# A change to a kernel

A Trainium2 kernel in raw Bass. Each change is traced through the code before it is run; then its result is given, and at the end why.

## The inputs

From the reference program:

~~~python
D_MODEL = 1024
BATCH = 1
SEQ = 128
DEPTH = 2
DEC_BATCH = 1
DEC_SEQ = 256
PAST_LEN = 128
GRID_W = 64
GROUP_W = D_MODEL // 4
HEAD_DIM = 64
MIX_W = 4 * GROUP_W
CONV_W = GROUP_W
MLA_HEADS = GROUP_W // HEAD_DIM
MLA_NOPE = HEAD_DIM
MLA_ROPE = HEAD_DIM // 2
MLA_V = HEAD_DIM
Q_LORA = D_MODEL // 4
KV_LORA = D_MODEL // 8
RET_HEADS = GROUP_W // HEAD_DIM
RET_DK = HEAD_DIM
RET_DV = HEAD_DIM
RET_CHUNK = 64
POOL_WINDOWS = (2, 4, 8, 16)
POOL_GROUPS = 4
POOL_CH = GROUP_W // POOL_GROUPS
PEER_HEADS = 8
PEER_N_KEYS = 128
PEER_EXPERTS = PEER_N_KEYS * PEER_N_KEYS
PEER_TOPK = 16
PEER_QDIM = 128
PEER_HALF = PEER_QDIM // 2
ROPE_BASE = 10000.0
AXIS_PAIRS = MLA_ROPE // 4
Q_BLOCK = 128
TOKEN_BLOCK = 128
EPS = 1e-6
OFF_MLA = 3 * CONV_W
OFF_RET = OFF_MLA + Q_LORA + KV_LORA + MLA_ROPE
OFF_POOL = OFF_RET + 4 * GROUP_W
IN_COLS = OFF_POOL + GROUP_W
kernel_name = 'hybrid_diffusion_prefix_step'
~~~

The reference program's inputs, by name, type and shape:

~~~text
x_prompt: float32 [1, 128, 1024]
x_sample: float32 [1, 256, 1024]
cache_mla_ckv: float32 [1, 2, 128, 128]
cache_mla_krope: float32 [1, 2, 128, 32]
state_ret: float32 [1, 2, 2, 4, 64, 64]
c: float32 [1, 1024]
c_ctx: float32 [1024]
w_mod: float32 [2, 1024, 6144]
b_mod: float32 [2, 6144]
norm1: float32 [2, 1024]
norm2: float32 [2, 1024]
w_in: float32 [2, 1024, 2464]
conv_w: float32 [2, 3, 256]
mla_q_norm: float32 [2, 256]
mla_w_uq: float32 [2, 256, 4, 96]
mla_kv_norm: float32 [2, 128]
mla_w_uk: float32 [2, 128, 4, 64]
mla_w_uv: float32 [2, 128, 4, 64]
ret_decay_logit: float32 [2, 2, 4]
pool_w: float32 [2, 4, 64, 64]
pool_scale: float32 [2, 256]
w_out: float32 [2, 1024, 1024]
peer_w_q: float32 [2, 1024, 1024]
peer_subkeys: float32 [2, 8, 2, 128, 64]
peer_u: float32 [2, 16384, 1024]
peer_v: float32 [2, 16384, 1024]
norm_f: float32 [1024]
~~~

## The kernel

This version passes the check below. Parts that the changes do not touch are left out, as marked.

~~~python
from contextlib import ExitStack
import numpy as np
import concourse.bass as bass
from concourse import mybir
F32 = mybir.dt.float32
U32 = mybir.dt.uint32
ALU = mybir.AluOpType
ACT = mybir.ActivationFunctionType
AX = mybir.AxisListType.X
P = 128
D = 1024
DC = D // P
DEPTH = 2
SEQ = 128
DEC = 256
# ... lines 16 to 18 left out
HEADS = GROUP_W // HD
# ... lines 20 to 22 left out
KV_LORA = D // 8
# ... lines 24 to 32 left out
PEER_H = 8
# ... lines 34 to 36 left out
PICKS = PEER_H * TOPK
LOWEST = -3.0e38
G = 4
U_SLOTS = G + 2
V_SLOTS = G + 2
# ... lines 42 to 47 left out
FIRST_BLOCKS = 5
# ... lines 49 to 51 left out
TILES = [[0], [1, 2], [3], [4, 5]]
STREAM = [0, 1, 0, 1]
LAYER = [0, 0, 1, 1]
M_OF = [0, 1, 1, 2, 3, 3]
XBUF = [0, 1, 2, 0, 1, 2]
PROJ = [[0], [1, 2], [4, 3], [5]]
# ... lines 58 to 63 left out
    got = [("zm", t) for t in ts] + [("wide", m, "conv", t) for t in ts]
# ... lines 65 to 74 left out
def beats(stage):
# ... lines 76 to 91 left out
        got = [(4, []), (3, [("xnT", *a, b) for b in range(2)])]
# ... lines 93 to 102 left out
    ts, nt = TILES[m], len(TILES[m])
# ... lines 104 to 106 left out
        got = [(3, [])] * nt
# ... lines 108 to 117 left out
    if kind == "ret":
        got = [(1, [("inn", m, 0, i) for i in range(nt)])]
        for h in range(HEADS):
            got.append((2, [("inn", m, h + 1, i) for i in range(nt) if h + 1 < HEADS] + [("oh", m, h)]))
# ... lines 122 to 125 left out
    if kind == "pool":
        return [(3, [("pl", m, b) for b in range(2)]), (2, [("plo", m, b) for b in range(2)])]
# ... lines 128 to 133 stand in the diff
    got = [(w, 0.0) for w, _ in beats(stage)]
    n = len(got)
# ... lines 136 to 141 left out
    if kind == "decay":
        return [(0.0, 7.0)]
    if kind == "ln":
        got[0] = (0.0, 2.4)
    elif kind == "finish":
        got = [(0.0, 4.2)] + [(0.0, 3.5)] * (n - 1)
    elif kind == "out":
        got = [got[0]] + [(w, 1.4) for w, _ in got[1:]]
    elif kind in ("mla", "conv", "ret"):
        ts, nt, s = TILES[a[0]], len(TILES[a[0]]), STREAM[a[0]]
# ... lines 152 to 170 left out
        got = [(p + HANDOVER_US, v + HANDOVER_US) for p, v in got]
# ... lines 172 to 174 left out
def weight_blocks(stage):
# ... lines 176 to 178 left out
    elif kind == "in":
        m = a[0]
        last = PROJ[m][-1]
        yield ("w_in", LAYER[m], [(OFF_MLA, LAT)], ("zm", last))
        yield ("w_in", LAYER[m], [(0, 512)], ("wide", m, "conv", last))
        yield ("w_in", LAYER[m], [(512, GROUP_W), (OFF_POOL, GROUP_W)], ("wide", m, "mixed", last))
        yield ("w_in", LAYER[m], [(OFF_RET, 512)], ("wide", m, "qk", last))
        yield ("w_in", LAYER[m], [(OFF_RET + 512, 512)], ("rvg", last))
    elif kind == "out":
        for b in range(2):
# ... lines 189 to 195 stand in the diff
        yield ("cond", 0)
    elif kind == "logs":
        yield from [("abs_logit", 0), ("log1p", 0), ("decay_log", 0)]
    elif kind == "modrow":
        yield ("mrow", tuple(a))
    elif kind == "modscale":
        yield ("mods", tuple(a))
    elif kind == "keys":
        yield ("sk", a[0])
    elif kind == "decay":
        yield from (("decay_arg", (a[0], h)) for h in range(HEADS))
        yield from (("decay_exp", (a[0], h)) for h in range(HEADS))
        yield from (("decay_col", (a[0], i)) for i in range(2 * HEADS))
    elif kind == "rms":
        yield ("sumsq", ("ln", 1, a[0]))
        yield ("std", ("ln", 1, a[0]))
        yield ("rms", a[0])
# ... lines 213 to 261 left out
            yield ("y_pool", (a[0], p))
    elif kind == "out":
# ... lines 264 to 269 stand in the diff
    elif kind == "topk":
        yield from [("gate_arg", tuple(a)), ("gate_exp", tuple(a)), ("picked", tuple(a))]
# ... lines 272 to 278 left out
def mod_stages(l, js):
    return [(kind, l, j) for j in js for kind in ("modrow", "modcol")]
def woven(names, stages):
    left = {key: [(stage, i) for i in range(len(beats(stage)))] for key, stage in stages.items()}
    return [left[name].pop(0) for name in names.split()]
def mixers(m):
    one = "mla ret mla ret mla ret mla ret mla ret ret mla ret conv mla mla ret mla pool ret mla pool"
    two = "mla ret mla ret mla mla ret mla ret mla mla ret mla mla mla mla conv mla ret mla pool mla ret mla ret mla pool mla ret mla"
    return woven(one if len(TILES[m]) == 1 else two, {"mla": ("mla", m), "conv": ("conv", m), "ret": ("ret", m), "pool": ("pool", m)})
def queries(m):
    ts = TILES[m]
    if len(ts) == 1:
# ... lines 291 to 297 stand in the diff
    got = [(("score", t), 0)]
    for g in range(halves):
        got += [(("topk", t, g), i) for i in range(len(beats(("topk", t, g))))]
# ... lines 301 to 303 left out
def schedule():
    def beats_of(stages):
        return [(w, (stage, i)) for stage in stages for i, (w, _) in enumerate(beats(stage))]
    def side_by_side(stages, others):
        main, side = [(beats(stage)[i][0], (stage, i)) for stage, i in stages], beats_of(others)
        total, n, at, got = sum(w for w, _ in main), len(side), 0, []
        for w, beat in main:
            got.append(beat)
            at += w
            while side and n - len(side) < n * at / total:
                got.append(side.pop(0)[1])
        return got + [beat for _, beat in side]
    def plain(stages):
        return [beat for _, beat in beats_of(stages)]
    def along(t, work):
        work = [(loads(stage)[i], (stage, i)) for stage, i in work]
        def deal(level):
            gaps, left = [[] for _ in range(NG)], list(work)
            for i in range(1, NG - TAIL):
                pe = dve = 0.0
                while left:
# ... lines 325 to 328 left out
                    gaps[i].append(left.pop(0)[1])
            return None if left else gaps
        level = shares(0.0, 0.0)[0]
        while deal(level) is None:
            level += 0.1
        got = []
        for i, gap in enumerate(deal(level)):
            got += gap + [("groups", t, i, i + 1)]
        return got
    ln_0 = [beat for _, beat in beats_of([("ln", 1, 0)])]
# ... lines 339 to 350 stand in the diff
    beside = [beat for _, beat in beats_of([("ln", 1, 1), ("ln", 1, 2)])]
    beside += picking[:GATE_BEAT] + project[:IN_HEAD // 2] + picking[GATE_BEAT:] + project[IN_HEAD // 2:IN_HEAD]
    picking = plain([("topk", 0, 1)])
# ... lines 354 to 357 left out
    order += beside
    order += along(0, late + mixers(1) + queries(1) + search(1, 1, 1) + plain(mod_stages(0, range(10, 12)) + [("gatey", 0)]))
    order += along(1, plain([("finish", 0)] + choose(1)[2:] + choose(2) + mod_stages(1, range(12))
                            + [("modscale", 1, 1), ("modscale", 1, 2), ("keys", 1), ("decay", 1), ("gatey", 1)]))
    order += along(2, plain([("finish", 1), ("ln", 1, 4), ("ln", 1, 3), ("in", 2)]) + mixers(2) + queries(2) + search(2, 3, 2)
                   + plain([("gatey", 2)]))
    order += along(3, plain([("finish", 2), ("ln", 1, 5), ("in", 3)]) + mixers(3) + queries(3) + search(3, 4, 1) + plain([("gatey", 3)]))
    order += along(4, plain([("finish", 3)] + choose(4)[2:] + choose(5) + [("gatey", 4)]))
    order += along(5, plain([("finish", 4), ("gatey", 5)]))
    order += [beat for _, beat in beats_of([("finish", 5)])]
# ... lines 368 to 390 left out
def plan():
    ring, taken = 6, 2
    order = schedule()
    bank, place, blocks, value, total = {}, {}, [], {}, {}
    uses, at, size = [0] * ring, 0, ring
    for what, i, *_ in order:
        if what == "groups":
            if size == ring:
                size, at = ring - taken, 0
            continue
        for key in beats(what)[i][1]:
            bank[key] = (at, uses[at])
            place[key] = len(place)
            uses[at] += 1
            at = (at + 1) % size
# ... lines 406 to 410 left out
    blocks.sort(key=lambda b: place[b[3]])
    return ring, taken, uses, order, bank, blocks, value
# ... lines 413 to 426 stand in the diff
        def sem(name):
            return ctx.enter_context(nc.semaphore(name))
        ident = sb("ident", [P, P])
# ... lines 430 to 434 left out
        VC = 68
        cols = sb("cols", [P, VC + 96])
        cond = sb("cond", [P, 2 * DC + 30])
        pair_sum = sb("pair_sum", [P, 2])
        log_decay = sb("log_decay", [P, 16])
        kvn = sb("kvn", [P, KV_LORA])
# ... lines 441 to 449 left out
        decay = sb("decay", [P, HEADS, 3 * P])
# ... lines 451 to 453 left out
        hT = sb("hT", [P, DC, DEC])
        yT = hT
        xn = sb("xn", [P, D])
        wring = sb("wring", [P, WSLOTS, DC, 512])
# ... lines 458 to 464 left out
        at = [0]
# ... lines 466 to 479 left out
        at[0] = 0
# ... lines 481 to 490 left out
        assert at[0] <= 6144, at[0]
        rel = s_sb[:, 1024:1024 + 6 * P].rearrange("p (r n) -> p r n", r=2)
        vec_rows = scratch[0:96, 0:2 * P].rearrange("p (r n) -> p r n", r=2)
        qpT = sb("qpT", [P, PEER_H, DEC])
        shared = qpT[:, :, :].rearrange("p h n -> p (h n)")
# ... lines 496 to 499 left out
        stat = sb("stat", [P, 64])
        inn = shared[:, 0:4 * DEC].rearrange("p (h i n) -> p h i n", h=2, i=2)
# ... lines 502 to 507 stand in the diff
        vbuf = sb("vbuf", [P, V_SLOTS, D])
        dot = sb("dot", [P, G])
# ... lines 510 to 514 left out
        psum = [ctx.enter_context(nc.psum_tensor(f"bank{i}", [P, 512], F32)) for i in range(RING - TAKEN)]
# ... lines 516 to 518 left out
        bank_filled = [sem(f"bank_filled{i}") for i in range(RING)]
        bank_free = [sem(f"bank_free{i}") for i in range(RING)]
# ... lines 521 to 543 left out
        lat_ready = sem("lat_ready")
# ... lines 545 to 560 left out
        gate_ready = sem("gate_ready")
        mixed_ready = sem("mixed_ready")
# ... lines 563 to 568 stand in the diff
        picked_ready = sem("picked_ready")
        y_taken = sem("y_taken")
        updated_ready = sem("updated_ready")
# ... lines 572 to 584 stand in the diff
        dve_done = sem("dve_done")
        act_done = sem("act_done")
# ... lines 587 to 597 left out
        def slot(*key):
            return BANK[key][0]
        def use(*key):
            return BANK[key][1] + 1
        def nth(name, key):
            return VALUE[name, key]
        def beat_of(i, stage, running, body, *args):
            if i == 0:
                running[stage] = body(*args)
            if running[stage] is None:
                assert len(beats(stage)) == 1, stage
            else:
                assert next(running[stage], "over") is None, stage
                if i == len(beats(stage)) - 1:
# ... lines 612 to 614 left out
        def tok(m, t):
            return TILES[m].index(t), slice(P * POS[t], P * POS[t] + P)
# ... lines 617 to 622 stand in the diff
        SMALL.append((iota16[:, :], c["iota16"].partition_broadcast(P)))
        SMALL.append((pos3[:, :, :], c["pos3"]))
        SMALL.append((cs[:, :, :, :], c["rope"]))
        SMALL.append((band[:, :, :, :], c["band"]))
        SMALL.append((edge[:, :, :, :], c["edge"]))
# ... lines 628 to 634 stand in the diff
                     (ctx_ckv[:, :], a["cache_mla_ckv"][0, l]), (ctx_kr[:, :], kr_dram[0, l])]
            for g in range(2):
                half = slice(HD * g, HD * g + HD)
                loads.append((w_pool[half, :, :], a["pool_w"][l, g:4:2].rearrange("q i o -> i q o")))
                for r in range(2):
# ... lines 640 to 645 stand in the diff
        ROWS = [(0, 8, a["c_ctx"].rearrange("(k p) -> k p", p=P)), (8, 8, a["c"][0].rearrange("(k p) -> k p", p=P)),
                (16, 16, a["norm1"].rearrange("l (k p) -> (l k) p", p=P)),
# ... lines 648 to 655 left out
        def _(sp):
            for r0, n, src in ROWS:
                sp.dma_start(vec_rows[r0:r0 + n, 0, :], src).then_inc(rows_landed, 16)
# ... lines 659 to 671 stand in the diff
                weight(n)
            sp.dma_start(x[:, 0, :], a["x_prompt"][0]).then_inc(x_landed[0], 16)
            for n in range(WSLOTS, FIRST_BLOCKS):
                weight(n)
# ... lines 676 to 681 stand in the diff
                if stage == "groups" or i:
                    continue
                if stage == ("keys", 1):
                    sp.wait_ge(picked_ready, nth("picked", (2, 1)))
                    sp.wait_ge(mixed_ready, nth("mixed", TILES[1][-1]))
                    layer_constants(1)
                if stage == ("finish", 3):
                    sp.wait_ge(y_conv_ready, nth("y_conv", 3))
                    sp.dma_start(normf, a["norm_f"].partition_broadcast(P)).then_inc(normf_landed, 16)
                for what, layer, _, last in weight_blocks(stage):
                    while n <= block_at[what, layer, last]:
                        weight(n)
                        n += 1
        @block.tensor
# ... lines 696 to 703 stand in the diff
                pe.wait_ge(bank_free[slot("vec")], use("vec"))
                ps = psum[slot("vec")]
                pe.transpose(ps[:, 0:VC], vec_rows[0:VC, 0, :], ident[0:VC, 0:VC])
                pe.transpose(ps[:, VC:VC + 96], vec_rows[0:96, 1, :], ident[0:96, 0:96]).then_inc(bank_filled[slot("vec")], 1)
                pe.wait_ge(cond_ready, nth("cond", 0))
            def modrow(l, j):
                key = ("modrow", l, j)
                w = weights("w_mod", l, key)
                pe.wait_ge(bank_free[slot(*key)], use(*key))
                ps = psum[slot(*key)]
                for k in range(DC):
# ... lines 715 to 726 left out
            def keys(l):
# ... lines 728 to 737 left out
            def ln(which, t):
# ... lines 739 to 749 left out
                if which == 2:
                    pe.wait_ge(hT_ready, nth("hT", (which, t)))
# ... lines 752 to 759 left out
            def project(m):
                l = LAYER[m]
                last = PROJ[m][-1]
# ... lines 763 to 768 left out
                for t in PROJ[m]:
                    pe.wait_ge(hT_ready, nth("hT", (1, t)))
# ... lines 771 to 787 left out
            def mla(m):
# ... lines 789 to 791 left out
                for t in TILES[m]:
                    i, cc = tok(m, t)
                    if s == 1 and i == 0:
                        pe.wait_ge(bank_free[slot("ctxT", m)], use("ctxT", m))
                        ps = psum[slot("ctxT", m)]
                        pe.transpose(ps[:, 0:P], ctx_ckv[:, :], ident[:, :]).then_inc(bank_filled[slot("ctxT", m)], 1)
# ... lines 798 to 869 left out
            def ret(m):
                l, s, nt = LAYER[m], STREAM[m], len(TILES[m])
                T = P * nt
                pe.wait_ge(rqk_ready, nth("rqk", m))
                def inner(h):
                    q, g = h // 2, HD * (h % 2)
                    for i in range(nt):
                        pe.wait_ge(bank_free[slot("inn", m, h, i)], use("inn", m, h, i))
                        ps = psum[slot("inn", m, h, i)]
                        pe.matmul(ps[:, 0:T], rqk[g:g + HD, 2 + q, span([TILES[m][i]])],
                                                          rqk[g:g + HD, q, span(TILES[m])], start=True, stop=True).then_inc(bank_filled[slot("inn", m, h, i)], 1)
                inner(0)
                yield
                for h in range(HEADS):
# ... lines 884 to 886 left out
                    for i in range(nt):
                        pe.wait_ge(bank_free[slot("inn", m, h, i)], use("inn", m, h, i) + 1)
                        pe.wait_ge(rvg_ready, nth("rvg", TILES[m][i]))
# ... lines 890 to 922 left out
            def pool_(m):
                l, s, nt = LAYER[m], STREAM[m], len(TILES[m])
# ... lines 925 to 961 left out
            def out(m):
                gate(1, m, LAYER[m], STREAM[m])
# ... lines 964 to 966 left out
                for b in range(2):
                    w = weights("w_out", LAYER[m], ("mix", TILES[m][-1], b))
                    for t in TILES[m]:
# ... lines 970 to 974 left out
                        for k in range(DC):
                            mm = pe.matmul(ps[:, :], yT[:, k, cc], w[:, k, :], start=(k == 0), stop=(k == DC - 1))
                        mm.then_inc(bank_filled[slot("mix", t, b)], 1)
                        yield
            def query(m):
# ... lines 980 to 985 stand in the diff
                        key = ("qp", m, 4 * b + i)
                        pe.wait_ge(bank_free[slot(*key)], use(*key))
                        ps = psum[slot(*key)]
                        for k in range(DC):
                            mm = pe.matmul(ps[:, 0:T], w[:, k, P * i:P * i + P], hT[:, k, span(TILES[m])], start=(k == 0), stop=(k == DC - 1))
                        mm.then_inc(bank_filled[slot(*key)], 1)
                        yield
            def score(t):
                m = M_OF[t]
                _, cc = tok(m, t)
                pe.wait_ge(sk_ready, nth("sk", LAYER[m]))
                for b in range(4):
                    pe.wait_ge(bank_free[slot("s", t, b)], use("s", t, b))
                    ps = psum[slot("s", t, b)]
                    for i in range(4):
                        h, g = 4 * (b // 2) + i, HD * (b % 2)
                        pe.wait_ge(qp_ready, nth("qp", (m, h)))
# ... lines 1003 to 1007 left out
            def groups(t, lo, hi):
                def group(i, first, last):
                    rows = [r for r in range(G) if not on_vector(PICKS * t + G * i + r)]
# ... lines 1011 to 1060 left out
        def _(act):
# ... lines 1062 to 1075 left out
            def logs():
# ... lines 1077 to 1080 left out
            def modrow(l, j):
# ... lines 1082 to 1089 left out
                act.sem_inc(mrow_ready, 1)
            def keys(l):
# ... lines 1092 to 1096 left out
                act.sem_inc(sk_ready, 1)
            def decay_(l):
                for h in range(HEADS):
                    act.wait_ge(decay_arg_ready, nth("decay_arg", (l, h)))
                    act.activation(decay[:, h, :], decay[:, h, :], ACT.Exp).then_inc(decay_exp_ready, 1)
# ... lines 1102 to 1105 left out
            def rms(t):
                std(("ln", 1, t), (stat[:, 47 + t:48 + t], stat[:, 2:3], D))
            def ln(which, t):
# ... lines 1109 to 1111 left out
                if early(which, t):
                    act.wait_ge(bank_filled[slot("xnT", 2, 0, 1)], use("xnT", 2, 0, 1))
                    act.wait_ge(rms_ready, nth("rms", t))
                    act.activation(xn[:, :], x[:, XBUF[t], :], ACT.Copy, scale=stat[:, 47 + t:48 + t]).then_inc(xn_ready, 1)
# ... lines 1116 to 1131 left out
                act.sem_inc(hT_ready, 1)
                yield
                if which == 2:
                    for b in range(2):
# ... lines 1136 to 1139 left out
                        act.sem_inc(h2_ready, 1)
                    yield
            def project(m):
                if m:
                    act.wait_ge(mixed_ready, nth("mixed", TILES[m - 1][-1]))
                    act.wait_ge(cache_stored, 32 * (LAYER[m - 1] + 1))
                for key in projection(m):
# ... lines 1147 to 1149 left out
                    if kind == "zm":
                        act.activation(zm[:, i, :], ps[:, 0:LAT], ACT.Copy).then_inc(bank_free[slot(*key)], 1)
                        act.wait_ge(bank_free[slot(*key)], use(*key) + 1)
                        act.sem_inc(zm_ready, 1)
                    elif kind == "wide":
# ... lines 1155 to 1160 left out
                        act.activation(by_token[:, staged(m, part, t), 0:n], ps[:, 0:n], ACT.Copy).then_inc(bank_free[slot(*key)], 1)
                        act.wait_ge(bank_free[slot(*key)], use(*key) + 1)
                        act.sem_inc(staged_ready, 1)
                        if part == "mixed":
                            act.sem_inc(zp_ready, 1)
                    elif kind == "turn":
                        part = key[2]
                        dst = {"conv": za[:, 0:4, span([t])], "mixed": za[:, 4:6, span([t])], "qk": rqk[:, :, span([t])]}[part]
                        n = TURNED[part]
                        act.activation(dst, ps[:, 0:P * n].rearrange("p (k n) -> p k n", k=n), ACT.Copy).then_inc(bank_free[slot(*key)], 1)
                        act.wait_ge(bank_free[slot(*key)], use(*key) + 1)
                        if part == "mixed" and t == PROJ[m][-1]:
                            act.sem_inc(za_ready, 1)
                        if part == "qk" and t == PROJ[m][-1]:
                            act.sem_inc(rqk_ready, 1)
                    else:
                        act.activation(rv[:, i, 0, :], ps[:, 0:GROUP_W], ACT.Copy)
                        act.activation(rv[:, i, 1, :], ps[:, GROUP_W:512], ACT.Silu).then_inc(bank_free[slot(*key)], 1)
                        act.wait_ge(bank_free[slot(*key)], use(*key) + 1)
                        act.sem_inc(rvg_ready, 1)
# ... lines 1181 to 1190 stand in the diff
                    act.activation(ckvT[:, 0:P], psum[slot("ctxT", m)][:, 0:P], ACT.Copy)\
                       .then_inc(bank_free[slot("ctxT", m)], 1)
                    act.wait_ge(bank_free[slot("ctxT", m)], use("ctxT", m) + 1)
                    act.sem_inc(ctxT_ready, 1)
                for t in TILES[m]:
# ... lines 1196 to 1202 left out
                    for k in range(2):
                        act.activation(qlT[:, k, cc], ps[:, P * k:P * k + P], ACT.Identity,
                                       scale=cols[:, QNORM + 2 * l + k:QNORM + 2 * l + k + 1])
                    k0 = P * (i + nk - len(TILES[m]))
                    act.activation(ckvT[:, k0:k0 + P], ps[:, 2 * P:3 * P], ACT.Copy).then_inc(bank_free[slot("latT", t)], 1)
                    act.wait_ge(bank_free[slot("latT", t)], use("latT", t) + 1)
                    act.sem_inc(latT_ready, 1)
                    yield
                for t in TILES[m]:
# ... lines 1212 to 1217 left out
                    act.sem_inc(qT_ready, 1)
                    yield
                for h in range(HEADS):
# ... lines 1221 to 1224 left out
                    act.sem_inc(kT_ready, 1)
                yield
                for k in range(nk):
# ... lines 1228 to 1231 left out
                    act.sem_inc(v_ready, 1)
                yield
                for t in TILES[m]:
# ... lines 1235 to 1246 left out
                    for h in range(HEADS):
# ... lines 1248 to 1253 left out
                        act.sem_inc(pT_ready, 1)
                        if h % 2:
# ... lines 1256 to 1259 left out
                            act.sem_inc(y_mla_ready, 1)
                            yield
            def ret(m):
                for h in range(HEADS + 1):
                    yield
                if STREAM[m] == 0:
# ... lines 1266 to 1272 left out
                    act.sem_inc(state_ready, 1)
# ... lines 1274 to 1276 left out
                for t in TILES[m]:
# ... lines 1278 to 1286 left out
                    act.sem_inc(y_ret_ready, 1)
                    yield
            def pool_(m):
                T = P * len(TILES[m])
                l = LAYER[m]
                for b in range(2):
# ... lines 1293 to 1296 left out
                    act.sem_inc(pooled_ready, 1)
                yield
                for b in range(2):
                    act.wait_ge(bank_filled[slot("plo", m, b)], use("plo", m, b))
                    act.activation(yT[:, 6 + b, span(TILES[m])], psum[slot("plo", m, b)][:, 0:T], ACT.Identity, scale=cols[:, POOLS + 2 * l + b:POOLS + 2 * l + b + 1])\
                       .then_inc(bank_free[slot("plo", m, b)], 1)
                    act.wait_ge(bank_free[slot("plo", m, b)], use("plo", m, b) + 1)
                    act.sem_inc(y_pool_ready, 1)
                yield
            def out(m):
                for b in range(2):
                    act.wait_ge(bank_filled[slot("gate", 1, m, b)], use("gate", 1, m, b))
                    act.activation(gate_row[:, 512 * b:512 * b + 512], psum[slot("gate", 1, m, b)][:, 0:512], ACT.Copy)\
                       .then_inc(bank_free[slot("gate", 1, m, b)], 1)
                    act.wait_ge(bank_free[slot("gate", 1, m, b)], use("gate", 1, m, b) + 1)
                    act.sem_inc(gate_ready, 1)
# ... lines 1313 to 1315 left out
                    yield
            def query(m):
# ... lines 1318 to 1323 stand in the diff
                       .then_inc(bank_free[slot("qp", m, h)], 1)
                    act.wait_ge(bank_free[slot("qp", m, h)], use("qp", m, h) + 1)
                    act.sem_inc(qp_ready, 1)
                    yield
            def score(t):
                if t:
                    act.wait_ge(picked_ready, nth("picked", (t - 1, 1)))
                if STREAM[M_OF[t]] == 0:
                    act.wait_ge(cache_stored, 32 * (LAYER[M_OF[t]] + 1))
                for b in range(4):
                    act.wait_ge(bank_filled[slot("s", t, b)], use("s", t, b))
                    act.activation(s_sb[:, 512 * b:512 * b + 512], psum[slot("s", t, b)][:, 0:512], ACT.Copy)\
                       .then_inc(bank_free[slot("s", t, b)], 1)
                    act.wait_ge(bank_free[slot("s", t, b)], use("s", t, b) + 1)
                    act.sem_inc(scores_ready, 1)
# ... lines 1339 to 1353 left out
            def groups(t, lo, hi):
                def group(i):
                    act.wait_ge(u_free, PICKS * t + G * i + G)
                    act.activation(act_dot[:, :], dot[:, :], ACT.Gelu_apprx_tanh).then_inc(gelu_done, 1)
                    for r in range(G):
# ... lines 1359 to 1365 left out
                        act.activation(diag[:, (n - 1) % DIAGS, :], ident[:, :], ACT.Copy, scale=coef[:, i % 2, r:r + 1]).then_inc(diag_built, 1)
                if lo == 0:
# ... lines 1368 to 1372 left out
                    for b in range(TAKEN):
                        act.activation(h2_bank[:, b, :], h2[:, XBUF[t], 512 * b:512 * b + 512], ACT.Copy).then_inc(h2_placed, 1)
# ... lines 1375 to 1418 left out
        def _(dve):
# ... lines 1420 to 1423 left out
            def rstd(dst, key):
                dve.sem_inc(sumsq_ready, 1)
# ... lines 1426 to 1428 left out
            def start(_):
                for b in range(RING):
                    dve.sem_inc(bank_free[b], 1)
                dve.memset(cond[:, :], 0.0).then_inc(cond_padded, 1)
                dve.wait_ge(ident_landed, 16)
                dve.tensor_reduce(pair_sum[:, :], ident[:, :].rearrange("p (g r) -> p r g", g=4)[:, 0:2, :], AX, ALU.add).then_inc(pair_sum_ready, 1)
                dve.wait_ge(cond_ready, nth("cond", 0))
            def logs():
# ... lines 1437 to 1453 left out
            def modscale(l, which):
# ... lines 1455 to 1461 left out
            def decay_(l):
                dve.wait_ge(layer_landed[l], 16 * N_LAYER)
                for h in range(HEADS):
                    f, b = 8 * l + h, 8 * l + 4 + h
                    dve.tensor_scalar(decay[:, h, :], rel[:, 1, :], log_decay[:, b:b + 1], None, ALU.mult).then_inc(dve_done, counted())
                    dve.wait_ge(dve_done, steps[0])
                    dve.scalar_tensor_tensor(out=decay[:, h, :], in0=rel[:, 0, :], scalar=log_decay[:, f:f + 1],
                                                 in1=decay[:, h, :], op0=ALU.mult, op1=ALU.add).then_inc(decay_arg_ready, 1)
                    dve.wait_ge(decay_arg_ready, nth("decay_arg", (l, h)))
                for h in range(HEADS):
                    dve.wait_ge(decay_exp_ready, nth("decay_exp", (l, h)))
                    dve.tensor_scalar(decay[:, h, :], decay[:, h, :], K_SCALE, None, ALU.mult).then_inc(dve_done, counted())
                    dve.wait_ge(dve_done, steps[0])
                    mid = decay[:, h, P:2 * P]
                    dve.scalar_tensor_tensor(out=mid, in0=ident[:, :], scalar=K_SCALE, in1=mid, op0=ALU.mult, op1=ALU.add).then_inc(dve_done, counted())
                    dve.wait_ge(dve_done, steps[0])
                dve.wait_ge(decay_col_ready, nth("decay_col", (l, 7)))
            def rms(t):
# ... lines 1480 to 1484 left out
                dve.sem_inc(rms_ready, 1)
# ... lines 1486 to 1520 left out
            def mla(m):
                l, s, nk = LAYER[m], STREAM[m], nk_of(m)
                for t in TILES[m]:
# ... lines 1524 to 1533 left out
                    rstd(stat[:, 18:20], ("mla", t))
                    dve.tensor_scalar(lat[:, i, 0:Q_LORA], z[:, 0:Q_LORA], stat[:, 18:19], None, ALU.mult).then_inc(dve_done, counted())
                    dve.wait_ge(dve_done, steps[0])
                    if s == 1:
# ... lines 1538 to 1543 stand in the diff
                    yield
                for t in TILES[m]:
                    yield
                for t in TILES[m]:
# ... lines 1548 to 1558 left out
                    dve.sem_inc(qtok_ready, 1)
# ... lines 1560 to 1581 left out
            def conv(m):
# ... lines 1583 to 1585 left out
                dve.wait_ge(bank_filled[slot("rvg", TILES[m][-1])], use("rvg", TILES[m][-1]))
                u, acc = xn[:, 0:T], xn[:, 256:256 + T]
                for f in range(2):
# ... lines 1589 to 1591 left out
                    dve.tensor_tensor(u, za[:, 2 + f, span(TILES[m])], za[:, 4 + f, span(TILES[m])], ALU.mult).then_inc(dve_done, counted())
# ... lines 1593 to 1608 left out
            def ret(m):
                l, s, nt = LAYER[m], STREAM[m], len(TILES[m])
# ... lines 1611 to 1636 left out
                for h in range(HEADS):
                    for i in range(nt):
# ... lines 1639 to 1641 left out
                        dve.tensor_tensor(inn[:, h % 2, i, 0:T], ps[:, 0:T],
                                                        decay[:, h, P - P * i:P - P * i + T], ALU.mult).then_inc(bank_free[slot(*key)], 1)
# ... lines 1644 to 1661 left out
                for t in TILES[m]:
# ... lines 1663 to 1680 left out
                    dve.tensor_tensor(o_tok[:, i, :], o_tok[:, i, :], rv[:, POS[t], 1, :], ALU.mult).then_inc(ret_out_ready, 1)
# ... lines 1682 to 1684 left out
            def out(m):
                yield
                for b in range(2):
                    dve.wait_ge(gate_ready, nth("gate", (m, b)))
                    hb = slice(512 * b, 512 * b + 512)
                    for t in TILES[m]:
# ... lines 1691 to 1693 left out
                        dve.tensor_tensor(product, ps[:, :], gate_row[:, hb], ALU.mult).then_inc(bank_free[slot(*key)], 1)
# ... lines 1695 to 1775 left out
            def finish(t):
# ... lines 1777 to 1781 left out
                dve.sem_inc(y_taken, 1)
# ... lines 1783 to 1810 left out
            def groups(t, lo, hi):
                def add_rows(i):
                    for r in range(G):
# ... lines 1814 to 1817 left out
                        if vector_rows(n) - 1 == (vector_rows(PICKS * t - 1) if t else 0):
                            dve.tensor_scalar(acc[:, :], vbuf[:, n % V_SLOTS, :], coef[:, i % 2, r:r + 1], None, ALU.mult).then_inc(v_added, 1)
# ... lines 1820 to 1876 left out
        def _(pool):
            def fetch(rows, buf, landed, slots, n):
                t, p = n // PICKS, n % PICKS
                pool.indirect_dma_start(buf[:, n % slots, :], None, rows, bass.IndirectOffsetOnAxis(eidx[:, t % 2, p:p + 1], 0))\
                    .then_inc(landed[n % slots], 16)
            def fetch_u(n):
                if n >= U_SLOTS:
                    pool.wait_ge(u_free, n - U_SLOTS + 1)
                fetch(u_rows, ubuf, u_landed, U_SLOTS, n)
            def fetch_v(n):
                held = n - V_SLOTS
                if held >= 0 and on_vector(held):
                    pool.wait_ge(v_added, vector_rows(held))
# ... lines 1890 to 1896 stand in the diff
                pool.dma_start(dst, src).then_inc(layer_landed[0], 16)
            pool.dma_start(keys_home, keys_rows(0)).then_inc(keys_landed[0], 16)
# ... lines 1899 to 1909 left out
def shape_constants():
    f = np.float32
    u = np.arange(3 * P)[None, :] - P - np.arange(P)[:, None]
    rel = np.stack([np.maximum(u, 0), np.maximum(-u, 0)], 1).astype(f)
# ... lines 1914 to 1963 left out
~~~

## The check

Each version is built for the chip and then run in the instruction-level simulator with its race detector on. The run must end, and the outputs must be finite and agree with the reference within bounds. A version can fail by a data race, a semaphore race, a deadlock, NaN or inf, wrong values, a read of memory that it has not written, or a refusal by the build. The simulator fills memory that was never written with NaN and refuses most reads of bytes that still belong to an earlier tile. The race detector takes semaphore waits and drains, with what follows from them, as order. Queue order serves between TensorE's matmuls and transposes, except in the row-tile case below; on another engine it does not order a compute instruction's write after an earlier compute instruction's read, whatever the distance. It also counts as data races, when nothing orders them, two engines on one PSUM bank and 32-partition quadrant, reads included; two matmuls from different row tiles of one tiling mode into one bank and quadrant; and two Pool instructions in which different Q7 cores both read or both write the same 16 partitions, the cores being counted from each operand's start partition. A wait on an engine's compute instruction covers its earlier compute instructions. Most reads of SBUF or PSUM bytes last written under another tensor's name are refused, padding included.

## Change 1, to the kernel above

~~~diff
--- before.py
+++ after.py
@@ -128,6 +128,8 @@
     if kind == "out":
         return [(4, [("gate", 1, m, b) for b in range(2)])] + [(8, [("mix", t, b)]) for b in range(2) for t in ts]
     assert kind == "q"
+    if nt == 1:
+        return [(5.2, [("qw", m, b)]) for b in range(2)] + [(1.7, [("qt", m, b)]) for b in range(2)]
     return [(1.7 * nt, [("qp", m, h)]) for h in range(PEER_H)]
 def loads(stage):
     kind, *a = stage
@@ -189,7 +191,8 @@
             yield ("w_out", LAYER[a[0]], [(512 * b, 512)], ("mix", TILES[a[0]][-1], b))
     elif kind == "q":
         for b in range(2):
-            yield ("peer_w_q", LAYER[a[0]], [(512 * b, 512)], ("qp", a[0], 4 * b + 3))
+            last = ("qw", a[0], b) if len(TILES[a[0]]) == 1 else ("qp", a[0], 4 * b + 3)
+            yield ("peer_w_q", LAYER[a[0]], [(512 * b, 512)], last)
 def announced(stage):
     kind, *a = stage
     if kind == "start":
@@ -264,6 +267,8 @@
         yield from (("gate", (a[0], b)) for b in range(2))
         yield from (("mixed", t) for t in TILES[a[0]])
     elif kind == "q":
+        if len(TILES[a[0]]) == 1:
+            yield from (("query_row", (a[0], b)) for b in range(2))
         yield from (("qp", (a[0], h)) for h in range(PEER_H))
     elif kind == "score":
         yield from (("scores", (a[0], b)) for b in range(4))
@@ -291,7 +296,7 @@
         got = woven("out out out ln ln", {"out": ("out", m), "ln": ("ln", 2, ts[0])})
     else:
         got = woven("out out out out first out first second second", {"out": ("out", m), "first": ("ln", 2, ts[0]), "second": ("ln", 2, ts[1])})
-    return got + [(("q", m), i) for i in range(PEER_H)]
+    return got + [(("q", m), i) for i in range(len(beats(("q", m))))]
 def rows_of(m):
     return [(("ln", 2, t), 2) for t in TILES[m]]
 def search(m, t, halves):
@@ -339,12 +344,12 @@
     order = [beat for _, beat in beats_of([("start", 0)] + mod_stages(0, range(2)))] + ln_0[:1]
     order += [beat for _, beat in beats_of(mod_stages(0, range(2, 4)) + [("modscale", 0, 1)])] + ln_0[1:]
     project_0 = [beat for _, beat in beats_of([("in", 0)])]
-    side = [beat for _, beat in beats_of([("logs",), ("rms", 1), ("rms", 2), ("keys", 0), ("decay", 0)])]
+    side = [(("mla", 0), 0)] + plain([("logs",), ("decay", 0), ("rms", 1), ("rms", 2), ("keys", 0)])
     order += project_0[:IN_FIRST]
     for k, beat in enumerate(project_0[IN_FIRST:]):
         n = len(project_0) - IN_FIRST
         order += [beat] + side[len(side) * k // n:len(side) * (k + 1) // n]
-    order += side_by_side(mixers(0), mod_stages(0, range(4, 10)) + [("modscale", 0, 2)])
+    order += side_by_side(mixers(0)[1:], mod_stages(0, range(4, 10)) + [("modscale", 0, 2)])
     order += queries(0) + [(("score", 0), 0)] + rows_of(0)
     project = [beat for _, beat in beats_of([("in", 1)])]
     picking = plain([("topk", 0, 0)])
@@ -413,14 +418,18 @@
 def hybrid_step(nc, a, c, outs):
     y_prompt, y_sample, new_ckv, new_krope, new_state = outs
     RING, TAKEN, USES, ORDER, BANK, BLOCKS, VALUE = plan()
-    WSLOTS = 2
+    WSLOTS, HEAD_SLOTS = 2, 4
     block_at = {}
     for n, (what, layer, cols, last) in enumerate(BLOCKS):
         block_at[what, layer, last] = n
-    landed_at, per_slot = [], [0] * WSLOTS
+    head_blocks = block_at["peer_w_q", 0, ("qw", 0, 1)] + 1
+    slot_of, held_by, landed_at, per_slot = [], [], [], [0] * HEAD_SLOTS
     for n, (_, _, cols, _) in enumerate(BLOCKS):
-        per_slot[n % WSLOTS] += 16 * len(cols)
-        landed_at.append(per_slot[n % WSLOTS])
+        at = n % HEAD_SLOTS if n < head_blocks else n % WSLOTS
+        held_by.append(max((k for k in range(n) if slot_of[k] == at), default=None))
+        slot_of.append(at)
+        per_slot[at] += 16 * len(cols)
+        landed_at.append(per_slot[at])
     with ExitStack() as ctx:
         def sb(name, shape, dt=F32):
             return ctx.enter_context(nc.sbuf_tensor(name, shape, dt))
@@ -502,6 +511,7 @@
         o_tok = sb("o_tok", [P, 2, GROUP_W])
         state_out = shared[0:HD, 6 * DEC:8 * DEC]
         product = pT[:, :, :].rearrange("p g n -> p (g n)")[:, 0:512]
+        query_row = [product, o_tok[:, :, :].rearrange("p i n -> p (i n)")]
         eidx = sb("eidx", [P, 2, PICKS], U32)
         gates = sb("gates", [P, 2, PICKS])
         ubuf = sb("ubuf", [P, U_SLOTS, D])
@@ -563,6 +573,7 @@
         h2_ready = sem("h2_ready")
         h2_placed = sem("h2_placed")
         qp_ready = sem("qp_ready")
+        query_row_ready = sem("query_row_ready")
         scores_ready = sem("scores_ready")
         gate_arg_ready = sem("gate_arg_ready")
         gate_exp_ready = sem("gate_exp_ready")
@@ -572,13 +583,14 @@
         normf_landed = sem("normf_landed")
         ctxT_ready = sem("ctxT_ready")
         final_ready = sem("final_ready")
-        w_landed = [sem(f"w_landed{i}") for i in range(WSLOTS)]
+        w_landed = [sem(f"w_landed{i}") for i in range(HEAD_SLOTS)]
         small_landed = sem("small_landed")
         ident_landed = sem("ident_landed")
         x_landed = [sem(f"x_landed{i}") for i in range(3)]
         rows_landed = sem("rows_landed")
         keys_landed = [sem(f"keys_landed{l}") for l in range(DEPTH)]
         layer_landed = [sem(f"layer_landed{l}") for l in range(DEPTH)]
+        kvn_landed = [sem(f"kvn_landed{l}") for l in range(DEPTH)]
         cache_stored = sem("cache_stored")
         state_stored = sem("state_stored")
         y_stored = sem("y_stored")
@@ -617,6 +629,11 @@
         def mrow(l, j):
             home = vbuf[:, 0, :] if l == 0 and j < 10 else hT[:, 0:4, :].rearrange("p f n -> p (f n)")
             return home[:, 512 * (j % 2):512 * (j % 2) + 512]
+        def block_home(n):
+            if slot_of[n] < WSLOTS:
+                return wring[:, slot_of[n], :, :]
+            rows = ubuf[:, 0:4, :] if slot_of[n] == WSLOTS else vbuf[:, 1:5, :]
+            return rows.rearrange("p r (k n) -> p (r k) n", n=512)
         def span(tiles):
             return slice(P * POS[tiles[0]], P * POS[tiles[0]] + P * len(tiles))
         SMALL = []
@@ -628,7 +645,7 @@
         SMALL.append((logit[:, 0, :], a["ret_decay_logit"].rearrange("l r h -> (l r h)").partition_broadcast(P)))
         N_SMALL = len(SMALL)
         def layer_loads(l):
-            loads = [(rel[:, :, :], c["rel"]), (kvn[:, :], a["mla_kv_norm"][l].partition_broadcast(P)),
+            loads = [(rel[:, :, :], c["rel"]),
                      (w_uq[:, :, :], a["mla_w_uq"][l].rearrange("(k p) h d -> p k (h d)", p=P)),
                      (w_ukv[:, 0, :], a["mla_w_uk"][l].rearrange("r h d -> r (h d)")),
                      (w_ukv[:, 1, :], a["mla_w_uv"][l].rearrange("r h d -> r (h d)")),
@@ -640,6 +657,8 @@
                     loads.append((s0[half, :, HD * r:HD * r + HD], a["state_ret"][0, l, r, g:4:2].rearrange("q k v -> k q v")))
             return loads
         N_LAYER = len(layer_loads(0))
+        def kv_norm(l):
+            return a["mla_kv_norm"][l].partition_broadcast(P)
         keys_home = cand[:, 0:1024].rearrange("n (h d) -> n h d", h=2 * PEER_H)
         def keys_rows(l):
             return a["peer_subkeys"][l].rearrange("h q n d -> n (h q) d")
@@ -659,13 +678,14 @@
             sp.dma_start(vec_rows[0:96, 1, :], a["b_mod"].rearrange("l (k p) -> (l k) p", p=P)).then_inc(rows_landed, 16)
             def weight(n):
                 what, layer, cc, last = BLOCKS[n]
-                if n >= WSLOTS:
-                    sp.wait_ge(bank_filled[slot(*BLOCKS[n - WSLOTS][3])], use(*BLOCKS[n - WSLOTS][3]))
+                if held_by[n] is not None:
+                    key = BLOCKS[held_by[n]][3]
+                    sp.wait_ge(bank_filled[slot(*key)], use(*key))
                 off = 0
                 for c0, w in cc:
-                    sp.dma_start(wring[:, n % WSLOTS, :, off:off + w],
+                    sp.dma_start(block_home(n)[:, :, off:off + w],
                                  a[what][layer].rearrange("(k p) n -> p k n", p=P)[:, :, c0:c0 + w])\
-                      .then_inc(w_landed[n % WSLOTS], 16)
+                      .then_inc(w_landed[slot_of[n]], 16)
                     off += w
             sp.dma_start(ident[:, :], c["ident"]).then_inc(ident_landed, 16)
             for n in range(WSLOTS):
@@ -676,6 +696,7 @@
             def layer_constants(l):
                 for dst, src in layer_loads(l):
                     sp.dma_start(dst, src).then_inc(layer_landed[l], 16)
+                sp.dma_start(kvn[:, :], kv_norm(l)).then_inc(kvn_landed[l], 16)
                 sp.dma_start(keys_home, keys_rows(l)).then_inc(keys_landed[l], 16)
             n = FIRST_BLOCKS
             for stage, i, *_ in ORDER:
@@ -696,8 +717,8 @@
         def _(pe):
             def weights(what, layer, last):
                 n = block_at[what, layer, last]
-                pe.wait_ge(w_landed[n % WSLOTS], landed_at[n])
-                return wring[:, n % WSLOTS, :, :]
+                pe.wait_ge(w_landed[slot_of[n]], landed_at[n])
+                return block_home(n)
             def start(_):
                 pe.wait_ge(rows_landed, 16 * (len(ROWS) + 1))
                 pe.wait_ge(ident_landed, 16)
@@ -980,6 +1001,24 @@
                 T = P * len(TILES[m])
                 for t in TILES[m]:
                     pe.wait_ge(hT_ready, nth("hT", (2, t)))
+                if len(TILES[m]) == 1:
+                    for b in range(2):
+                        key = ("qw", m, b)
+                        w = weights("peer_w_q", LAYER[m], key)
+                        pe.wait_ge(bank_free[slot(*key)], use(*key))
+                        for k in range(DC):
+                            mm = pe.matmul(psum[slot(*key)][:, 0:512], hT[:, k, span(TILES[m])], w[:, k, :], start=(k == 0), stop=(k == DC - 1))
+                        mm.then_inc(bank_filled[slot(*key)], 1)
+                        yield
+                    for b in range(2):
+                        key = ("qt", m, b)
+                        pe.wait_ge(query_row_ready, nth("query_row", (m, b)))
+                        pe.wait_ge(bank_free[slot(*key)], use(*key))
+                        for i in range(4):
+                            mm = pe.transpose(psum[slot(*key)][:, P * i:P * i + P], query_row[b][:, P * i:P * i + P], ident[:, :])
+                        mm.then_inc(bank_filled[slot(*key)], 1)
+                        yield
+                    return
                 for b in range(2):
                     w = weights("peer_w_q", LAYER[m], ("qp", m, 4 * b + 3))
                     for i in range(4):
@@ -1181,10 +1220,10 @@
                     yield
             def mla(m):
                 l, s, nk = LAYER[m], STREAM[m], nk_of(m)
-                act.wait_ge(bank_filled[slot("rvg", TILES[m][-1])], use("rvg", TILES[m][-1]))
                 for t in TILES[m]:
                     std(("mla", t), (stat[:, 18:19], stat[:, 16:17], Q_LORA), (stat[:, 19:20], stat[:, 17:18], KV_LORA))
                     yield
+                act.wait_ge(bank_filled[slot("rvg", TILES[m][-1])], use("rvg", TILES[m][-1]))
                 if s == 1:
                     act.wait_ge(picked_ready, nth("picked", (TILES[m][0] - 1, 1)))
                     act.wait_ge(bank_filled[slot("ctxT", m)], use("ctxT", m))
@@ -1318,6 +1357,23 @@
                 T = P * len(TILES[m])
                 if STREAM[m] == 0:
                     act.wait_ge(state_stored, 16 * (LAYER[m] + 1))
+                if len(TILES[m]) == 1:
+                    for b in range(2):
+                        key = ("qw", m, b)
+                        act.wait_ge(bank_filled[slot(*key)], use(*key))
+                        act.activation(query_row[b], psum[slot(*key)][:, 0:512], ACT.Copy).then_inc(bank_free[slot(*key)], 1)
+                        act.wait_ge(bank_free[slot(*key)], use(*key) + 1)
+                        act.sem_inc(query_row_ready, 1)
+                        yield
+                    for b in range(2):
+                        key = ("qt", m, b)
+                        act.wait_ge(bank_filled[slot(*key)], use(*key))
+                        act.activation(qpT[:, 4 * b:4 * b + 4, span(TILES[m])], psum[slot(*key)][:, 0:512].rearrange("p (h n) -> p h n", h=4), ACT.Copy)\
+                           .then_inc(bank_free[slot(*key)], 1)
+                        act.wait_ge(bank_free[slot(*key)], use(*key) + 1)
+                        act.sem_inc(qp_ready, 4)
+                        yield
+                    return
                 for h in range(PEER_H):
                     act.wait_ge(bank_filled[slot("qp", m, h)], use("qp", m, h))
                     act.activation(qpT[:, h, span(TILES[m])], psum[slot("qp", m, h)][:, 0:T], ACT.Copy)\
@@ -1538,6 +1594,7 @@
                         rope(krr[:, i:i + 1, :], z[:, Q_LORA + KV_LORA:LAT].unsqueeze(1), i, 1,
                                   tmp1[:, 0:ROPE].unsqueeze(1)).then_inc(dve_done, counted())
                         dve.wait_ge(dve_done, steps[0])
+                    dve.wait_ge(kvn_landed[l], 16)
                     dve.scalar_tensor_tensor(out=lat[:, i, Q_LORA:Q_LORA + KV_LORA], in0=zc, scalar=stat[:, 19:20],
                                                  in1=kvn[:, :], op0=ALU.mult, op1=ALU.mult).then_inc(lat_ready, 1)
                     dve.wait_ge(lat_ready, nth("lat", t))
@@ -1890,7 +1947,8 @@
                 elif held >= 0:
                     pool.wait_ge(v_free, tensor_rows(held))
                 fetch(v_rows, vbuf, v_landed, V_SLOTS, n)
-            pool.wait_ge(w_landed[(FIRST_BLOCKS - 2) % WSLOTS], landed_at[FIRST_BLOCKS - 2])
+            pool.dma_start(kvn[:, :], kv_norm(0)).then_inc(kvn_landed[0], 16)
+            pool.wait_ge(w_landed[slot_of[FIRST_BLOCKS - 2]], landed_at[FIRST_BLOCKS - 2])
             for dst, src in SMALL:
                 pool.dma_start(dst, src).then_inc(small_landed, 16)
             for dst, src in layer_loads(0):
~~~

### Trace

1. The diff, hunk by hunk.
   - `beats`, `weight_blocks`, `announced`, `queries`: with one tile, q has four beats with keys `qw` and `qt`, plus a new announcement `query_row`.
   - `schedule`: `("mla", 0)` beat 0 moves into the projection of m=0; `decay` moves ahead of `rms` and `keys`.
   - `hybrid_step`: `HEAD_SLOTS` 4, `slot_of`, `held_by`, `landed_at`; `block_home` adds `ubuf[:, 0:4]` and `vbuf[:, 1:5]`.
   - `query_row` aliases `product` (in `pT`) and `o_tok`. New semaphores: `query_row_ready`, two more `w_landed`, `kvn_landed`.
   - `kvn` leaves `layer_loads`; SP loads it for layer 1, Pool for layer 0.
   - PE and ACT `query` gain the one-tile branch; ACT `mla` moves its `rvg` wait; DVE `mla` gains a `kvn` wait; the Pool start wait is reindexed.

2. Shapes of `block_home`. `ubuf` is [P, 6, 1024]. Rows 0:4 split with n=512 give k=2, so [P, 8, 512], equal to a `wring` slot with DC=8. `vbuf` rows 1:5 give the same and stay clear of row 0, which `mrow` uses for l=0, j<10.

3. Slots by hand. Blocks in order are 4 modrow, 5 in, 6 modrow, 2 out and 2 q, so `head_blocks` is 19. Blocks 0..3 take slots 0..3 with `held_by` None. Block 4 takes slot 0 and waits on block 0; block 18 takes slot 2 and waits on block 14. Block 19 takes 19%2=1, whose last holder is 17; block 20 takes slot 0, held by 16; block 21 takes slot 1, held by 19. SP waits for the `bank_filled` of the holder's last key, and that matmul follows PE's `w_landed` wait, so increments for two blocks never mix on one semaphore. A block of two column ranges adds 32, and PE waits for the sum.

4. Can gathers overwrite a head block still being read? Slot 2 last holds block 18, read by `("qw", 0, 1)`; slot 3 last holds 15. Gathers need `eidx`, which comes from picking, after `scores_ready`. ACT raises that after PE `score(0)`, which follows the qw matmuls, and a wait on PE covers its earlier instructions. The exact Pool wait before the first fetch is left out, but the indices cannot exist earlier. The `vbuf` rows follow the same chain. Closed for the order of data.

5. Pool start. It waits for `w_landed[slot_of[3]]`, slot 3, at `landed_at[3]`=16. Only block 3 can have raised it, since block 7 waits for block 3 to be consumed. Formerly block 3 was issued after block 1 had been consumed, hence after PE's transposes of `vec_rows`; now it has no such wait. Do the Pool destinations overlap `vec_rows = scratch[0:96, 0:2 * P]`? `rel` begins at column 1024 of `s_sb`; `keys_home` is in `cand`. Where those lie in the scratch area is left out. No printed line shows an overlap with the first 256 columns.

6. `kvn`. It has its own buffer `sb("kvn", ...)`. Pool issues its load first and raises `kvn_landed[0]` to 16. DVE waits `kvn_landed[l], 16` before the `scalar_tensor_tensor`. For layer 1 SP reloads it after `mixed_ready` of m=1, behind every layer 0 read by `mla(1)`. `N_LAYER` is taken from the shortened list. Closed.

7. Early `mla(0)` beat 0. ACT formerly began with a wait on `rvg`, which PE fills only after further projection beats that wait for ACT's later copies (`staged_ready`); that would have been a cycle. The wait now stands after the `std` yield, before the writes of `ckvT` and `qlT`. Beat 0 on ACT writes only `stat`. `side[0]` is placed no sooner than after `project_0[IN_FIRST]`; `projection` starts with `("zm", t)`, so its input is not behind it. `mixers(0)[1:]` drops exactly the leading "mla".

8. Could PE fill `latT` in beat 0 and hold a bank that ACT frees only in beat 1? DVE yields once for `lat`, then once idle; ACT copies `latT` in its second beat. Before PE's loop with `ctxT` stand three unprinted lines, 789 to 791, room for one idle pass over the tiles. The printed part shows no bank taken in beat 0; the beats list is left out.

9. Numbering. `std` and `sumsq` are shared by mla, rms and ret. Mla's is now both ordered and issued before rms 1 and 2; it sits in mla's first beat, so numbering by stage start or by beat agrees. `ret` still starts after. Closed as far as the printed lines go.

10. DVE now writes `lat` before `decay_` reads `rel` and before PE reads `keys_home`. Does `lat` share scratch columns with them? The allocation of `lat` is left out. The printed views `rel` and `keys_home` name only `s_sb` and `cand`. This stays the main exposure. The reordered decay needs `logs` before it, which holds, and its own `layer_landed` wait stands at its top.

11. `query_row[0]` is `product`. Its last DVE read ends in `mixed`, then ln 2 sums squares, ACT makes `hT`, PE runs qw, and ACT waits on `bank_filled` before it writes. PE's earlier reads of `pT` are behind the same fill. ACT's next writes to `pT` come after its wait on the `qt` fills. `query_row[1]` is `o_tok`, 2*256=512 columns: PE's transposes of it precede `out`; DVE's next writes in `ret(1)` follow a wait on later PE fills. Both orders close.

12. Semaphores of q. `query_row_ready` goes 1, 2 for m=0 and 3, 4 for m=2, matching `announced`. Each increment follows ACT's wait for its own copy, `bank_free` at use+1. `qp_ready` rises by 4 per half: heads 0..3 need 1..4, met at 4, and heads 4..7 at 8; m=1 then counts from 9. The sequencer `sem_inc` is not a DMA completion. The generators yield four times for four beats, then return.

13. Operands. Each qw matmul writes 512 fp32 columns, one bank. The four fp32 transposes fill 4*128 columns of one bank, and no accumulation is open there. ACT reads it as [P, 4, 128] and writes `qpT[:, 4b:4b+4, ...]` in the same shape. PE issues qw0, qw1, then qt0, which waits only on ACT's copy of qw0, so there is no cycle.

14. Weighing. Every printed new access has an ordering line. The riskiest is the early `lat` write together with the earlier Pool loads, whose placement is unprinted; `kvn_landed` closes its one visible new dependency. The head slots close through `held_by` and the chain to `eidx`. The forecast is a pass, with a data race in the shared scratch area as the alternative.

Verdict before the run: it passes the check (chance of passing: 69 in 100).

### Result

The version passed the check. It also gave the right result on a Trainium2 chip.

## Why change 1 passed

A near version failed with a data race:

~~~text
RaceCondition: Single-core race (core 0)
READ(kvn) without proper synchronization with prior op WRITE(kvn) that updates layer_landed0 to 32, but this READ only waited on layer_landed0 >= 0. The prior op is SDMA packets on SWDGE queue 0 (qPoolDynamic) engines 0,1,2,3,4,5,6,7,8,9,10,11,12,13,14,15 (#7 on engine 0).
Prior Instruction I-13325 :  PL DMACopy out=[dt.float32@kvn_set:[[128, 128], [1, 128]]] in=[dt.float32@in_mla_kv_norm_dram_set:[[0, 128], [1, 128]]] queue=qPoolDynamic mode=Copy oob_is_err=True cce_op=AluOpType.bypass single_packet=False ant_dge_precooked=False  update:S[layer_landed0]+=16
[cut]
~~~

From that version to this one:

~~~diff
--- before.py
+++ after.py
@@ -591,4 +591,5 @@
         keys_landed = [sem(f"keys_landed{l}") for l in range(DEPTH)]
         layer_landed = [sem(f"layer_landed{l}") for l in range(DEPTH)]
+        kvn_landed = [sem(f"kvn_landed{l}") for l in range(DEPTH)]
         cache_stored = sem("cache_stored")
         state_stored = sem("state_stored")
@@ -645,5 +646,5 @@
         N_SMALL = len(SMALL)
         def layer_loads(l):
-            loads = [(rel[:, :, :], c["rel"]), (kvn[:, :], a["mla_kv_norm"][l].partition_broadcast(P)),
+            loads = [(rel[:, :, :], c["rel"]),
                      (w_uq[:, :, :], a["mla_w_uq"][l].rearrange("(k p) h d -> p k (h d)", p=P)),
                      (w_ukv[:, 0, :], a["mla_w_uk"][l].rearrange("r h d -> r (h d)")),
@@ -657,4 +658,6 @@
             return loads
         N_LAYER = len(layer_loads(0))
+        def kv_norm(l):
+            return a["mla_kv_norm"][l].partition_broadcast(P)
         keys_home = cand[:, 0:1024].rearrange("n (h d) -> n h d", h=2 * PEER_H)
         def keys_rows(l):
@@ -694,4 +697,5 @@
                 for dst, src in layer_loads(l):
                     sp.dma_start(dst, src).then_inc(layer_landed[l], 16)
+                sp.dma_start(kvn[:, :], kv_norm(l)).then_inc(kvn_landed[l], 16)
                 sp.dma_start(keys_home, keys_rows(l)).then_inc(keys_landed[l], 16)
             n = FIRST_BLOCKS
@@ -1591,4 +1595,5 @@
                                   tmp1[:, 0:ROPE].unsqueeze(1)).then_inc(dve_done, counted())
                         dve.wait_ge(dve_done, steps[0])
+                    dve.wait_ge(kvn_landed[l], 16)
                     dve.scalar_tensor_tensor(out=lat[:, i, Q_LORA:Q_LORA + KV_LORA], in0=zc, scalar=stat[:, 19:20],
                                                  in1=kvn[:, :], op0=ALU.mult, op1=ALU.mult).then_inc(lat_ready, 1)
@@ -1943,4 +1948,5 @@
                     pool.wait_ge(v_free, tensor_rows(held))
                 fetch(v_rows, vbuf, v_landed, V_SLOTS, n)
+            pool.dma_start(kvn[:, :], kv_norm(0)).then_inc(kvn_landed[0], 16)
             pool.wait_ge(w_landed[slot_of[FIRST_BLOCKS - 2]], landed_at[FIRST_BLOCKS - 2])
             for dst, src in SMALL:
~~~

The weakest place is the early `("mla", 0)` beat. Its DVE part reads `kvn` in `scalar_tensor_tensor(... in1=kvn[:, :] ...)`.

In the kernel before the change, `kvn` was the second entry of `layer_loads`. Its only printed DVE cover was in `decay_`: `dve.wait_ge(layer_landed[l], 16 * N_LAYER)`. The `("decay", 0)` stage then came before `mixers(0)`, so DVE had met that wait. The change puts `("mla", 0), 0` at the head of `side`, ahead of `("decay", 0)`, and that cover is gone for the first read.

The near version kept `kvn` in `layer_loads`. Its message names the pair's buffer: WRITE(kvn) by a Pool DMA "that updates layer_landed0 to 32", the second 16, against a READ(kvn) that waited only on `layer_landed0 >= 0`. The reader's instruction is cut; it is likely the DVE line quoted above.

This version gives the load its own semaphore and waits `dve.wait_ge(kvn_landed[l], 16)` just before the read. One DMA raises each `kvn_landed[l]`, so 16 means that all of it has landed. Pool issues it before its own `w_landed` wait, so the early beat does not have to wait behind the small loads. The deciding rule is in the check and the message; the Trainium skill's page "DMA: Bandwidth & Descriptors" likewise says only the full 16 means landed.

The trace in hindsight. The forecast was right. Step 6 decided it: own semaphore, Pool's load first, DVE's wait before the read. It did not say which earlier wait the moved beat lost; that was `layer_landed` in `decay_`.

Step 13 is false in "waits only on ACT's copy of qw0": the `qt` branch waits on `query_row_ready` and also on `bank_free[slot(*key)]` at `use(*key)`. The conclusion stands, since the run ended.

The recount of step 3 holds: 4+5+6+2+2 = 19 blocks, with 18 in slot 2.

Steps 5, 8 and 10 rested on left-out lines: the placement of `s_sb`, `cand` and `lat` (that of `vec_rows` is printed), and the start of PE's `mla`. Step 4 left Pool's first-fetch wait unseen. The pass settles these for the simulator; the chip run gave the right result but proves no ordering.

To carry over. When a beat is moved ahead of another stage on the same engine, list each buffer it reads and check whether the wait covering that buffer stood in the stage now behind it, as `layer_landed` did in `decay_` for `kvn`.
